# A change to a kernel

A Trainium2 kernel in Tile. Each change is traced through the code before it is run; then its result is given, and at the end why.

## The inputs

From the reference program:

~~~python
D_MODEL = 1024
BATCH = 1
SEQ = 128
DEPTH = 2
DEC_BATCH = 1
DEC_SEQ = 256
PAST_LEN = 128
GRID_W = 64
HEAD_DIM = 128
A_HEADS = 4
A_DK = 128
A_DV = 128
SHORT_CONV = 5
DELTA_CHUNK = 64
B_Q_HEADS = 4
B_KV_HEADS = 2
WINDOW = 128
ATTN_BLOCK = 128
C_HEADS = 4
C_DK = 128
C_DV = 256
GATE_RANK = 16
GATE_NORM = 16.0
GLA_CHUNK = 16
D_FF = 2816
ROPE_THETA = 10000.0
EPS = 1e-6
N_MOD = 9
N_EVEN = (DEPTH + 1) // 2
N_ODD = DEPTH // 2
EVEN_SIZES = (2 * A_HEADS * A_DK + A_HEADS * A_DV, A_HEADS * A_DV, 2 * A_HEADS, 2 * A_HEADS,
              B_Q_HEADS * HEAD_DIM, B_KV_HEADS * HEAD_DIM, B_KV_HEADS * HEAD_DIM)
EVEN_IN = sum(EVEN_SIZES)
EVEN_MIX = A_HEADS * A_DV + B_Q_HEADS * HEAD_DIM
ODD_SIZES = (C_HEADS * C_DK, C_HEADS * C_DK, C_HEADS * C_DV, C_HEADS * C_DV, 2 * GATE_RANK)
ODD_IN = sum(ODD_SIZES)
ODD_MIX = C_HEADS * C_DV
F32 = jnp.float32
kernel_name = 'hybrid_diffusion_deltanet_swa_gla_step'
~~~

The reference program's inputs, by name, type and shape:

~~~text
x_prompt: float32 [1, 128, 1024]
x_sample: float32 [1, 256, 1024]
state_delta: float32 [1, 1, 2, 4, 128, 128]
cache_k: float32 [1, 1, 128, 2, 128]
cache_v: float32 [1, 1, 128, 2, 128]
state_gla: float32 [1, 1, 2, 4, 128, 256]
c: float32 [1, 1024]
c_ctx: float32 [1024]
norm_g: float32 [2, 3, 1024]
ada_w: float32 [2, 1024, 9216]
ada_b: float32 [2, 9216]
ffn_w_gu: float32 [2, 2, 1024, 5632]
ffn_w_down: float32 [2, 2, 2816, 1024]
even_w_in: float32 [1, 1024, 3088]
even_conv: float32 [1, 5, 1536]
even_a_log: float32 [1, 2, 4]
even_dt_bias: float32 [1, 2, 4]
even_onorm: float32 [1, 128]
even_sink: float32 [1, 4]
even_w_out: float32 [1, 1024, 1024]
odd_w_in: float32 [1, 1024, 3104]
odd_w_gate: float32 [1, 2, 16, 512]
odd_gate_bias: float32 [1, 2, 512]
odd_onorm: float32 [1, 256]
odd_w_out: float32 [1, 1024, 1024]
final_g: float32 [1024]
~~~

## The kernel

This version passes the check below. Parts that the changes do not touch are left out, as marked.

~~~python
from contextlib import ExitStack
from itertools import chain
import concourse.bass as bass
import concourse.tile as tile
from concourse import mybir
from concourse._compat import with_exitstack
F32 = mybir.dt.float32
F32R = mybir.dt.float32r
BF16 = mybir.dt.bfloat16
U32 = mybir.dt.uint32
AF = mybir.ActivationFunctionType
ALU = mybir.AluOpType
AX = mybir.AxisListType
PSUM = bass.MemoryType.PSUM
D = 1024
KD = 8
NP = 128
NS = 256
T = NP + NS
TC = T + 2
NF = 22
EPS = 1e-6
STREAMS = ((0, 0, NP), (1, NP, T))
class Net:
    def __init__(self, ctx, tc, a):
        self.ctx, self.tc, self.nc, self.a = ctx, tc, tc.nc, a
        pool = lambda name, bufs, **kw: ctx.enter_context(tc.tile_pool(name=name, bufs=bufs, **kw))
        self.const = pool("const", 1)
        self.ring = pool("ring", 3)
        self.adar = pool("adar", 2)
        self.keep = pool("keep", 1)
        self.dram = pool("dram", 1, space=bass.MemoryType.DRAM)
        self.small = pool("small", 2)
        self.tmp = pool("tmp", 2)
        self.acc = pool("acc", 3, space=PSUM)
        self.ps = pool("ps", 4, space=PSUM)
        self.pa = pool("pa", 1, space=PSUM)
        self.n = 0
        self.setup()
    def name(self, s):
        self.n += 1
        return f"{s}{self.n}"
    def setup(self):
        nc, a = self.nc, self.a
        self.x = self.keep.tile([128, KD, T], F32, tag="x", name="x")
        self.hh = self.keep.tile([128, KD, TC], F32R, name="hh")
        self.hl = self.keep.tile([128, KD, TC], F32R, name="hl")
        self.mod = self.keep.tile([128, 144, 2], F32, name="mod")
        self.ssum = self.keep.tile([128, T], F32, name="ssum")
        self.rb = self.keep.tile([128, TC], F32, name="rb")
        cond = self.const.tile([128, KD, 2], F32, name="cond")
        nc.sync.dma_start(cond, a["cond"])
        self.cs = self.const.tile([128, KD, 32], F32, name="cs")
        nc.vector.memset(self.cs, 0.0)
        nc.scalar.activation(self.cs[:, :, 0:2], cond, AF.Silu)
        self.vec = self.const.tile([128, 7, KD], F32, name="vec")
        nc.sync.dma_start(self.vec, a["vec"])
        self.adab = self.const.tile([128, 144], F32, name="adab")
        nc.sync.dma_start(self.adab, a["adab"])
        self.ident = self.const.tile([128, 128], F32, name="ident")
        nc.sync.dma_start(self.ident, a["ident"])
        self.ones = self.const.tile([128, 128], F32, name="ones")
        nc.vector.memset(self.ones, 1.0)
        nc.vector.memset(self.rb[:, T:TC], 1.0)
    def spill(self):
        self.xd = self.dram.tile([128, KD, T], F32, tag="xd", name=self.name("xd"))
        for k in range(0, KD, 4):
            self.nc.sync.dma_start(self.xd[:, k:k + 4], self.x[:, k:k + 4])
        return self.keep.tile([128, KD * T], F32, tag="x", name=self.name("hold"))
    def unspill(self):
        self.x = self.keep.tile([128, KD, T], F32, tag="x", name=self.name("x"))
        for k in range(0, KD, 2):
            self.nc.sync.dma_start(self.x[:, k:k + 2], self.xd[:, k:k + 2])
    def ada(self, c, pool=None):
        nc = self.nc
        ps = self.pa.tile([128, 512], F32, tag="pa", name=self.name("ada"))
        for k in range(KD):
            for gg in range(2):
                w = (pool or self.adar).tile([128, 1024], F32, tag="aw", name=self.name("aw"))
                nc.sync.dma_start(w, self.a["adaw"][c, k, gg])
                for g in range(2):
                    lo = 64 * gg + 32 * g
                    nc.tensor.matmul(ps[lo:lo + 32], self.cs[:, k, :], w[:, 512 * g:512 * g + 512],
                                     start=k == 0, stop=k == KD - 1)
            if k < KD - 1:
                yield
        sb = self.adar.tile([128, 1024], F32, tag="aw", name=self.name("adasb"))[:, 0:512]
        nc.scalar.copy(sb, ps)
        pt = self.pa.tile([128, 512], F32, tag="pa", name=self.name("adat"))
        for t in range(4):
            nc.tensor.transpose(pt[:, 128 * t:128 * t + 128], sb[:, 128 * t:128 * t + 128], self.ident)
        sl = slice(16 * c, 16 * c + 16)
        nc.vector.tensor_tensor(
            self.mod[:, sl, :].rearrange("p (g t) s -> p g t s", g=4),
            pt.rearrange("p (t g s) -> p g t s", t=4, g=4)[:, :, :, 0:2],
            self.adab[:, sl].rearrange("p (g t) -> p g t", g=4).unsqueeze(3).to_broadcast([128, 4, 4, 2]), op=ALU.add)
        yield
    def m(self, l, i):
        i = KD * (9 * l + i)
        return self.mod[:, i:i + KD, :]
    def split_w(self, src, n, to=None):
        nc = self.nc
        w = self.ring.tile([128, 1024], F32, tag="w", bufs=3, name=self.name("w"))
        nc.sync.dma_start(w[:, 0:n], src)
        wh, wl = to or [self.ring.tile([128, 1024], F32R, tag=t, bufs=2, name=self.name(t)) for t in ("wh", "wl")]
        nc.scalar.copy(wh[:, 0:n], w[:, 0:n])
        nc.vector.tensor_tensor(wl[:, 0:n], w[:, 0:n], wh[:, 0:n].bitcast(F32), op=ALU.subtract)
        return wh, wl
    def split(self, hi, lo, src):
        self.nc.scalar.copy(hi, src)
        self.nc.vector.tensor_tensor(lo, src, hi.bitcast(F32), op=ALU.subtract)
    def products(self, out, w, xh, xl, nk, m, first, last, k0=0):
        wh, wl = w
        for k in range(nk):
            sl = slice(k * m, k * m + m)
            for i, (s, mv) in enumerate(((wl, xh), (wh, xl), (wh, xh))):
                self.nc.tensor.matmul(out, s[:, sl], mv[:, k0 + k], start=first and k == 0 and i == 0,
                                      stop=last and k == nk - 1 and i == 2)
    def proj(self, src, m=128):
        w = src if isinstance(src, tuple) else self.split_w(src, KD * m)
        p = self.acc.tile([128, 512], F32, tag="acc", name=self.name("acc"))
        self.products(p[0:m, 0:TC], w, self.hh, self.hl, KD, m, True, True)
        return p[0:m, 0:TC]
    def scaled(self, p, t=None):
        if t is None:
            t = self.tmp.tile([128, TC], F32, tag="tg", name=self.name("tg"))
        m = p.shape[0]
        self.nc.vector.tensor_tensor(t[0:m], p, self.rb[0:m], op=ALU.mult)
        return t
    def proj_to(self, dst, src):
        t = self.scaled(self.proj(src))
        for s, lo, hi in STREAMS:
            self.nc.scalar.activation(dst[:, lo:hi], t[:, lo:hi], AF.Identity, bias=t[:, T + s:T + s + 1])
    def bank(self, tag="ps"):
        if tag == "pa":
            return self.pa.tile([128, 512], F32, tag="pa", name=self.name("pa"))
        if tag == "acc":
            return self.acc.tile([128, 512], F32, tag="acc", name=self.name("acc"))
        return self.ps.tile([128, 512], F32, tag=tag, name=self.name(tag))
    def out_proj(self, src, mh, ml, gate, after=None, early={}):
        for mm in range(4):
            w = early.get(mm) or self.split_w(src[mm], 1024)
            for i in range(2):
                p = self.bank("acc")
                wi = tuple(t[:, 512 * i:512 * i + 512] for t in w)
                self.products(p[:, 0:T], wi, mh, ml, 4, 128, True, True)
                self.residual(p, 2 * mm + i, gate)
                if after:
                    after(2 * mm + i)
    def begin_norm(self, l, i, shift, scale):
        nc = self.nc
        self.gs = self.small.tile([128, KD, 2], F32, tag="gs", name=self.name("gs"))
        nc.vector.scalar_tensor_tensor(self.gs, self.m(l, scale), 1.0,
                                       self.vec[:, 3 * l + i, :].unsqueeze(2).to_broadcast([128, KD, 2]),
                                       op0=ALU.add, op1=ALU.mult)
        self.split(self.hh[:, :, T:TC], self.hl[:, :, T:TC], self.m(l, shift))
    def norm_tile(self, k, square=True):
        nc = self.nc
        for s, lo, hi in STREAMS:
            nc.scalar.activation(self.hh[:, k, lo:hi], self.x[:, k, lo:hi], AF.Copy, scale=self.gs[:, k, s:s + 1])
        for s, lo, hi in STREAMS:
            nc.vector.scalar_tensor_tensor(self.hl[:, k, lo:hi], self.x[:, k, lo:hi], self.gs[:, k, s:s + 1],
                                           self.hh[:, k, lo:hi].bitcast(F32), op0=ALU.mult, op1=ALU.subtract)
        if square:
            self.square_tile(k)
    def rsqrt(self, v):
        nc = self.nc
        shape = list(v.shape)
        r = self.small.tile(shape, F32, tag="rsq_r", name=self.name("rsq"))
        t = self.small.tile(shape, F32, tag="rsq_t", name=self.name("rsq"))
        nc.scalar.activation(t, v, AF.Sqrt)
        nc.vector.reciprocal(r, t)
        nc.vector.tensor_tensor(t, r, r, op=ALU.mult)
        nc.vector.tensor_tensor(t, t, v, op=ALU.mult)
        nc.vector.tensor_scalar(t, t, -0.5, 1.5, op0=ALU.mult, op1=ALU.add)
        nc.vector.tensor_tensor(r, r, t, op=ALU.mult)
        return r
    def square_tile(self, k):
        nc = self.nc
        if k == 0:
            nc.scalar.activation(self.ssum, self.x[:, k], AF.Square)
            return
        sq = self.tmp.tile([128, T], F32, tag="sq", name=self.name("sq"))
        nc.scalar.activation(sq, self.x[:, k], AF.Square)
        if k < KD - 1:
            nc.vector.tensor_tensor(self.ssum, self.ssum, sq, op=ALU.add)
        else:
            self.sq = sq
    def end_norm(self):
        nc = self.nc
        p = self.ps.tile([128, 512], F32, tag="ps", name=self.name("ss"))
        for b in range(3):
            for i, q in enumerate((self.ssum, self.sq)):
                nc.tensor.matmul(p[:, b:b + 1], q[:, 128 * b:128 * b + 128], self.ones[:, 0:1], start=i == 0, stop=i == 1)
        v = self.small.tile([128, 3], F32, tag="sv", name=self.name("sv"))
        nc.vector.tensor_scalar(v, p[:, 0:3], 1.0 / D, EPS, op0=ALU.mult, op1=ALU.add)
        rs = self.rsqrt(v)
        dg = self.tmp.tile([128, 3, 128], F32, tag="sq", name=self.name("dg"))
        for b in range(3):
            nc.vector.tensor_scalar(dg[:, b], self.ident, rs[:, b:b + 1], None, op0=ALU.mult)
        p = self.ps.tile([128, 512], F32, tag="ps", name=self.name("rb"))
        nc.tensor.matmul(p[:, 0:T], self.ones, dg, start=True, stop=True)
        nc.scalar.copy(self.rb[:, 0:T], p[:, 0:T])
    def residual(self, p, k, gate, y_only=False):
        nc = self.nc
        for s, lo, hi in STREAMS:
            nc.vector.scalar_tensor_tensor(self.x[:, k, lo:hi], p[:, lo:hi], gate[:, k, s:s + 1],
                                           self.x[:, k, lo:hi], op0=ALU.mult, op1=ALU.add)
    def ffn(self, f, l, gate, after, side=iter(())):
        nc = self.nc
        hg = self.small.tile([128, KD, 2], F32, tag="hg", name=self.name("hg"))
        with self.tc.tile_pool(name=self.name("ffn"), bufs=1) as pool:
            ah = pool.tile([128, NF // 2, T], F32R, name=self.name("ah"))
            al = pool.tile([128, NF // 2, T], F32R, name=self.name("al"))
            work = lambda tag, n: pool.tile([128, n], F32, tag=tag, bufs=2, name=self.name(tag))
            for half in range(2):
                for jj in range(NF // 2):
                    j = half * (NF // 2) + jj
                    pg = self.proj(self.a["wgu"][f, 2 * j])
                    tg = self.scaled(pg)
                    sg = work("sg", T)
                    for s, lo, hi in STREAMS:
                        nc.scalar.activation(sg[:, lo:hi], tg[:, lo:hi], AF.Silu, bias=tg[:, T + s:T + s + 1])
                    pu = self.proj(self.a["wgu"][f, 2 * j + 1])
                    tu = self.scaled(pu, work("tu", TC))
                    a32 = work("a32", T)
                    for s, lo, hi in STREAMS:
                        nc.vector.scalar_tensor_tensor(a32[:, lo:hi], tu[:, lo:hi], tu[:, T + s:T + s + 1],
                                                       sg[:, lo:hi], op0=ALU.add, op1=ALU.mult)
                    self.split(ah[:, jj], al[:, jj], a32)
                    next(side, None)
                if half == 0:
                    nc.vector.tensor_scalar(hg, self.m(l, gate), 0.5, None, op0=ALU.mult)
                else:
                    after(None)
                for m in range(KD):
                    p = self.acc.tile([128, 512], F32, tag="acc", name=self.name("acc"))
                    for c0, c1 in ((0, 6), (6, 11)):
                        w = self.split_w(self.a["wdn"][f, half, m, :, c0:c1], (c1 - c0) * 128)
                        self.products(p[:, 0:T], w, ah, al, c1 - c0, 128, c0 == 0, c1 == 11, k0=c0)
                    self.residual(p, m, hg)
                    next(side, None)
                    if half == 1:
                        after(m)
    def norm_after(self, l, i, shift, scale):
        def f(m):
            if m is None:
                self.begin_norm(l, i, shift, scale)
            else:
                self.norm_tile(m)
                if m == KD - 1:
                    self.end_norm()
        return f
class Even:
    def __init__(self, n, o, late, after):
        self.n, self.o, self.late = n, o, late
        self.nc, self.a = n.nc, n.a
        self.after = after
    def t(self, shape, tag, bufs=1, dt=F32):
        return self.pool.tile(shape, dt, tag=tag, bufs=bufs, name=self.n.name(tag))
    def tl(self, shape, tag, bufs, dt=F32):
        return self.late.tile(shape, dt, tag=tag, bufs=bufs, name=self.n.name(tag))
    def weights(self):
        self.early = {}
        for j, tag, bufs in ((0, "LA", 6), (1, "LA", 6), (2, "LA", 6), (8, "XT", 2), (9, "BR", 2)):
            to = tuple(self.tl([128, 1024], tag, bufs, F32R) for _ in range(2))
            self.early[j] = self.n.split_w(self.a["evw"][j], 1024, to=to)
            yield
    def run(self, side):
        with self.n.tc.tile_pool(name="even", bufs=1) as self.pool:
            self.steps(side)
    def steps(self, side):
        n, a = self.n, self.a
# ... lines 274 to 288 left out
        self.attention_inputs(1)
        for d, b in ((0, 1), (1, 2), (0, 2), (1, 1)):
            self.group(d, b)
        on = [self.normed(b) for b in range(3)]
        self.attention(0)
        self.attention(1)
        gate = n.m(0, 5)
        n.unspill()
        n.out_proj(a["evo"][1], self.mh, self.ml, gate)
        self.mh = self.t([128, 4, T], "mh", dt=F32R)
        self.ml = self.t([128, 4, T], "ml", dt=F32R)
        n.nc.scalar.activation(self.gate, self.gate, AF.Silu)
        for b in range(3):
            self.merge(b, on[b])
        for _ in side:
            pass
        self.after(None)
        n.out_proj(a["evo"][0], self.mh, self.ml, gate, self.after)
    def load(self):
        n, nc, a = self.n, self.nc, self.a
# ... lines 309 to 314 left out
        nc.sync.dma_start(self.tri, a["tri"])
        self.lev = self.t([128, 2, 2, 128], "lev", dt=BF16)
        nc.sync.dma_start(self.lev, a["lev"])
        self.bd = self.t([128, 128], "bd", dt=BF16)
        nc.sync.dma_start(self.bd, a["bd"])
        self.cm = self.t([128, 5, 16], "cm")
        nc.sync.dma_start(self.cm, a["cm"])
        row = [self.t([128, 12, 128], "mh"), self.t([128, 4, 128], "ml")]
        nc.sync.dma_start(row[0], a["row"][:, 0:12])
        nc.sync.dma_start(row[1], a["row"][:, 12:16])
# ... lines 325 to 327 left out
    def project(self, blocks):
# ... lines 329 to 336 left out
        for j in blocks:
            t = n.scaled(n.proj(self.early.get(j) or a["evw"][j]))
            c = self.qk[:, j // 2, j % 2] if j < 8 else self.v[:, j - 8]
            for s, lo, hi in STREAMS:
                nc.scalar.activation(c[:, lo + 2 + 2 * s:hi + 2 + 2 * s], t[:, lo:hi], AF.Identity,
                                     bias=t[:, T + s:T + s + 1])
            if j < 8:
                self.conv(j)
    def conv(self, j):
        n, nc = self.n, self.nc
        c = self.qk[:, j // 2, j % 2] if j < 8 else self.v[:, j - 8]
        r = n.tmp.tile([128, TC], F32, tag="xg", name=n.name("cv"))
        nc.scalar.activation(r, c[:, 0:TC], AF.Copy, scale=self.convw[:, j, 0:1])
        for i in range(1, 5):
            nc.vector.scalar_tensor_tensor(r, c[:, i:i + TC], self.convw[:, j, i:i + 1], r, op0=ALU.mult, op1=ALU.add)
        nc.scalar.activation(c[:, 0:TC], r, AF.Silu)
    def write_strength(self):
        n, nc, a = self.n, self.nc, self.a
        t = n.scaled(n.proj(a["evba"], 16))
        ba = n.tmp.tile([16, T], F32, tag="sq", name=n.name("ba"))
        for s, lo, hi in STREAMS:
            nc.scalar.activation(ba[:, lo:hi], t[0:16, lo:hi], AF.Identity, bias=t[0:16, T + s:T + s + 1])
        p = n.bank()
        for b in range(3):
            nc.tensor.transpose(p[:, 16 * b:16 * b + 16], ba[:, 128 * b:128 * b + 128], n.ident[0:16, 0:16])
        self.ba = self.t([128, 3, 16], "ban")
        nc.vector.tensor_copy(self.ba, p[:, 0:48].rearrange("p (b c) -> p b c", b=3))
    def scalars(self):
        n, nc = self.n, self.nc
        sc = lambda name: self.t([128, 3, 8], name)
        bc = lambda v: v.unsqueeze(1).to_broadcast([128, 3, 8])
        V = nc.vector
        beta = sc("beta")
        nc.scalar.activation(beta, self.ba[:, :, 0:8], AF.Exp, scale=-1.0)
        V.tensor_scalar(beta, beta, 1.0, None, op0=ALU.add)
        V.reciprocal(beta, beta)
        x = sc("gx")
        V.tensor_tensor(x, self.ba[:, :, 8:16], bc(self.dtb), op=ALU.add)
        e = sc("ge")
        nc.scalar.activation(e, x, AF.Abs)
        nc.scalar.activation(e, e, AF.Exp, scale=-1.0)
        y = sc("gy")
        V.tensor_scalar(y, e, 2.0, None, op0=ALU.add)
        V.reciprocal(y, y)
        V.tensor_tensor(y, y, e, op=ALU.mult)
        y2 = sc("gy2")
        V.tensor_tensor(y2, y, y, op=ALU.mult)
        p = sc("gp")
        V.tensor_scalar(p, y2, 1.0 / 17, None, op0=ALU.mult)
        for i in range(15, 1, -2):
            V.scalar_tensor_tensor(p, p, 1.0 / i, y2, op0=ALU.add, op1=ALU.mult)
        V.scalar_tensor_tensor(p, p, 1.0, y, op0=ALU.add, op1=ALU.mult)
        V.tensor_scalar(x, x, 0.0, None, op0=ALU.max)
        V.scalar_tensor_tensor(p, p, 2.0, x, op0=ALU.mult, op1=ALU.add)
        ea = self.t([128, 8], "ea")
        nc.scalar.activation(ea, self.alog, AF.Exp)
        g = self.g = sc("g")
        V.scalar_tensor_tensor(g, p, -1.0, bc(ea), op0=ALU.mult, op1=ALU.mult)
        ps = n.bank()
        for d in range(2):
            nc.tensor.matmul(ps[:, 12 * d:12 * d + 12], self.tri[:, d], g[:, :, 4 * d:4 * d + 4], start=True, stop=True)
        nc.tensor.matmul(ps[:, 24:48], n.ones, g.rearrange("p b c -> p (b c)"), start=True, stop=True)
        gc = self.gc = sc("gc")
        V.tensor_copy(gc.rearrange("p b (d h) -> p d b h", d=2),
                      ps[:, 0:24].rearrange("p (d b h) -> p d b h", d=2, b=3))
        ngc = self.ngc = sc("ngc")
        V.tensor_scalar(ngc, gc, -1.0, None, op0=ALU.mult)
        gt = sc("gt")
        V.tensor_copy(gt, ps[:, 24:48].rearrange("p (b c) -> p b c", b=3))
        egc, self.ekd, self.egt = sc("egc"), sc("ekd"), sc("egt")
        self.egc = egc
        V.tensor_tensor(self.ekd, gt, gc, op=ALU.subtract)
        nc.scalar.activation(self.ekd, self.ekd, AF.Exp)
        nc.scalar.activation(egc, gc, AF.Exp)
        nc.scalar.activation(self.egt, gt, AF.Exp)
        ps = n.bank()
        for h in range(4):
            for z in range(2):
                sq = n.tmp.tile([128, TC], F32, tag="xg", name=n.name("sqk"))
                nc.scalar.activation(sq, self.qk[:, h, z, 0:TC], AF.Square)
                for b in range(3):
                    i = z * 12 + b * 4 + h
                    nc.tensor.matmul(ps[:, i:i + 1], sq[:, self.col(b)], n.ones[:, 0:1], start=True, stop=True)
        r2 = self.t([128, 24], "r2")
        V.tensor_scalar(r2, ps[:, 0:24], EPS, None, op0=ALU.add)
        self.qeps = self.t([128, 3, 4], "qeps")
        V.tensor_scalar(self.qeps.rearrange("p b h -> p (b h)"), r2[:, 12:24], 128 * EPS, None, op0=ALU.mult)
        r1 = n.rsqrt(r2[:, 0:12])
        V.tensor_tensor(r2[:, 0:12], r1, r1, op=ALU.mult)
        self.br, self.br2, self.nbe = sc("br"), sc("br2"), sc("nbe")
        hb = lambda v: v.rearrange("p (b h) -> p b h", b=3).unsqueeze(2).to_broadcast([128, 3, 2, 4])
        dd = lambda v: v.rearrange("p b (d h) -> p b d h", d=2)
        V.tensor_tensor(dd(self.br), dd(beta), hb(r1), op=ALU.mult)
        V.tensor_tensor(dd(self.br2), dd(beta), hb(r2[:, 0:12]), op=ALU.mult)
        V.scalar_tensor_tensor(self.nbe, self.br2, -1.0, egc, op0=ALU.mult, op1=ALU.mult)
    def col(self, b):
        lo = (0, 130, 258)[b]
        return slice(lo, lo + 128)
    def prepare(self, b):
        n, nc = self.n, self.nc
        V = nc.vector
# ... lines 438 to 441 left out
        for hp in range(2):
            p = n.bank()
            for i in range(2):
                h = 2 * hp + i
                nc.tensor.matmul(p[:, 256 * i:256 * i + 256], self.qk[:, h, 0, c], self.qk[:, h, :, c],
                                 start=True, stop=True)
            pk.append(p.rearrange("p (h z c) -> p h z c", h=2, z=2))
        for d in range(2):
            gr = n.bank().rearrange("p (h c) -> p h c", h=4)
            for h in range(4):
                nc.tensor.matmul(gr[:, h], self.g[:, b, 4 * d + h:4 * d + h + 1].to_broadcast([128, 128]),
                                 self.tri[:, d], start=True, stop=True)
            LA = self.tl([128, 2, 4, 128], "LA", 6)
            L, A = self.L[d, b], self.A[d, b] = LA[:, 0], LA[:, 1]
# ... lines 456 to 464 left out
    def solve(self):
        n, nc = self.n, self.nc
        V = nc.vector
        Lc = self.t([128, 2, 12, 16], "asc", bufs=2)
        X = self.X16 = self.t([128, 2, 12, 16], "X16")
        V.tensor_copy(X.rearrange("p d m c -> p (d m) c"), self.cm[:, 4].unsqueeze(1).to_broadcast([128, 24, 16]))
        for d in range(2):
            c32 = n.tmp.tile([128, 12, 32], F32, tag="xg", name=n.name("c32"))
# ... lines 473 to 476 left out
            hi = n.tmp.tile([128, 12, 16], F32, tag="sq", name=n.name("hi"))
# ... lines 478 to 481 left out
        def span(t, k, w):
            lo = k if w == 1 else 0
            return bass.AP(t.tensor, t.offset + lo, [list(t.ap[0]), [192 + 15 - k - lo, 2], [16, 12],
                                                     [0 if w == 1 else 1, k + 1]])
        for k in range(15):
# ... lines 487 to 493 left out
            u = n.tmp.tile([128, 2, 12, 16], F32, tag="sq", name=n.name("u"))
# ... lines 495 to 497 left out
    def group(self, d, b):
        n, nc = self.n, self.nc
        V = nc.vector
        c = self.col(b)
        L, A = self.L[d, b], self.A[d, b]
        bank4 = lambda: n.bank().rearrange("p (h c) -> p h c", h=4)
        four = lambda v: v.unsqueeze(1).to_broadcast([128, 4, 128])
        XX = self.tl([128, 2, 4, 128], "XT", 2)
        X, XT = XX[:, 0], XX[:, 1]
        BR = self.tl([128, 2, 4, 128], "BR", 2)
        B, R = BR[:, 0], BR[:, 1]
# ... lines 509 to 529 left out
        first, last = slice(0, 64), slice(64, 128)
# ... lines 531 to 545 left out
        S = self.S[:, d]
        if b:
# ... lines 548 to 550 left out
            for h in range(4):
                V.scalar_tensor_tensor(R[:, h], p[:, h], self.nbe[:, b, 4 * d + h:4 * d + h + 1], R[:, h],
                                       op0=ALU.mult, op1=ALU.add)
        p = bank4()
        for h in range(4):
            nc.tensor.matmul(p[:, h], XT[:, h], R[:, h], start=True, stop=True)
        W = self.t([128, 4, 128], "W", bufs=2)
        nc.scalar.copy(W, p)
        p = bank4()
        for h in range(4):
            nc.tensor.matmul(p[:, h], A[:, h], W[:, h], start=True, stop=True)
        o = self.ob.get(b)
        if o is None:
            o = self.ob[b] = self.t([128, 4, 128], f"ob{b}")
            nc.scalar.copy(o, p)
        else:
            V.tensor_tensor(o, p, o, op=ALU.add)
        if b:
            p = bank4()
            for h in range(4):
                nc.tensor.matmul(p[:, h], self.qk[:, h, 1, c], S[:, h], start=True, stop=True)
            for h in range(4):
                V.scalar_tensor_tensor(o[:, h], p[:, h], self.egc[:, b, 4 * d + h:4 * d + h + 1], o[:, h],
                                       op0=ALU.mult, op1=ALU.add)
        if b == 0 or b == 1 + d:
            p = bank4()
# ... lines 577 to 579 left out
            for h in range(4):
                nc.scalar.activation(kd[:, h], p[:, h], AF.Copy, scale=self.ekd[:, b, 4 * d + h:4 * d + h + 1])
            p = bank4()
            for h in range(4):
                nc.tensor.matmul(p[:, h], kd[:, h], W[:, h], start=True, stop=True)
            if b:
                for h in range(4):
                    V.scalar_tensor_tensor(S[:, h], S[:, h], self.egt[:, b, 4 * d + h:4 * d + h + 1], p[:, h],
                                           op0=ALU.mult, op1=ALU.add)
            else:
                so = B
                nc.scalar.copy(so, p)
                nc.sync.dma_start(self.o["sdel"][d], so)
    def normed(self, b):
        n, nc = self.n, self.nc
        o = self.ob[b]
        ss = self.t([128, 4], "oss", bufs=2)
        junk = self.t([128, 128], "junk")
        for h in range(4):
            nc.scalar.activation(junk, o[:, h], AF.Square, accum_out=ss[:, h:h + 1])
        nc.vector.scalar_tensor_tensor(ss, ss, 1.0 / 128, self.qeps[:, b], op0=ALU.mult, op1=ALU.add)
        r = n.rsqrt(ss)
        for h in range(4):
            nc.vector.tensor_scalar(o[:, h], o[:, h], r[:, h:h + 1], None, op0=ALU.mult)
        return o
    def attention_inputs(self, g):
        n, nc, a = self.n, self.nc, self.a
        V = nc.vector
        if g == 0:
# ... lines 609 to 612 left out
            nc.sync.dma_start(self.perm, a["perm"])
            self.am = self.t([128, 2, 384], "am", dt=BF16)
            nc.sync.dma_start(self.am, a["am"])
            self.ck = self.t([128, 2, 128], "ck")
# ... lines 617 to 625 left out
        vT = n.tmp.tile([128, T], F32, tag="xg", name=n.name("avT"))
        n.proj_to(vT, a["evw"][13 + 4 * g])
        p = n.bank("acc")
        for b in range(3):
            nc.tensor.transpose(p[:, 128 * b:128 * b + 128], vT[:, 128 * b:128 * b + 128], n.ident)
# ... lines 631 to 638 left out
        for dst, src in ((kr, kT[:, NP:T]), (qr[:, 0], qT[:, 0, NP:T]), (qr[:, 1], qT[:, 1, NP:T])):
            p = n.bank("acc")
            nc.tensor.matmul(p[:, 0:NS], self.perm, src, start=True, stop=True)
            rs = n.tmp.tile([128, NS], F32, tag="xg", name=n.name("rs"))
            V.tensor_tensor(rs, p[:, 0:NS], self.rope[:, 1], op=ALU.mult)
# ... lines 644 to 646 left out
    def attention(self, g):
        n, nc = self.n, self.nc
        V = nc.vector
# ... lines 650 to 653 left out
        scale = 128 ** -0.5
        for b in range(3):
            tok = slice(128 * b, 128 * b + 128)
            for i in range(2):
# ... lines 658 to 662 left out
                P = self.t([128, 384], "asc", bufs=2)
# ... lines 664 to 684 left out
                PT = self.t([128, 384], "aPT", bufs=2)
# ... lines 686 to 689 left out
    def gates(self):
        n, nc, a = self.n, self.nc, self.a
        self.gate = self.t([128, 4, T], "gate")
        for h in range(4):
            n.proj_to(self.gate[:, h], a["evw"][20 + h])
    def merge(self, b, on):
        n, nc = self.n, self.nc
        p = n.bank().rearrange("p (h c) -> p h c", h=4)
        tok = slice(128 * b, 128 * b + 128)
        for h in range(4):
            nc.tensor.transpose(p[:, h], on[:, h], n.ident)
        m = self.t([128, 4, 128], "W", bufs=2)
        nc.vector.scalar_tensor_tensor(m, p, self.onorm, self.gate[:, :, tok], op0=ALU.mult, op1=ALU.mult)
        n.split(self.mh[:, :, tok], self.ml[:, :, tok], m)
class Odd:
    def __init__(self, n, o, late, after):
        self.n, self.o, self.late = n, o, late
        self.nc, self.a = n.nc, n.a
        self.after = after
    def t(self, shape, tag, bufs=1, dt=F32):
        return self.pool.tile(shape, dt, tag=tag, bufs=bufs, name=self.n.name(tag))
    def tl(self, shape, tag, dt=F32):
        return self.late.tile(shape, dt, tag=tag, bufs=1, name=self.n.name(tag))
    def weights(self):
        self.early = {}
        halves = [t[:, 1024 * i:1024 * i + 1024] for tag, k in (("Q", 2), ("S1", 2), ("vn", 3), ("mhl", 3))
                  for t in [self.tl([128, 1024 * k], tag, F32R)] for i in range(k)]
        for j in range(len(halves) // 2):
            self.early[j] = self.n.split_w(self.a["odw"][j], 1024, to=(halves[2 * j], halves[2 * j + 1]))
            yield
    def run(self, side):
        with self.n.tc.tile_pool(name="odd", bufs=1) as self.pool:
            self.steps(side)
    def steps(self, side):
        n = self.n
        self.load()
# ... lines 726 to 733 left out
        for _ in scores:
            pass
        gate = n.m(1, 5)
        self.operands(1)
        for _ in side:
# ... lines 739 to 745 left out
        n.out_proj(self.a["odo"][1], self.mh[1], self.ml[1], gate, self.after, early)
    def operands(self, half):
        if half == 0:
            m = self.tl([128, 2, 4, T], "mhl", F32R)
            self.mh, self.ml = [m[:, 0]], [m[:, 1]]
        else:
            self.mh.append(self.t([128, 4, T], "G0", dt=F32R))
            self.ml.append(self.t([128, 4, T], "G1", dt=F32R))
        g = self.gate[half]
        self.nc.scalar.activation(g, g, AF.Silu)
        for b in range(3):
            self.output(half, b)
    def load(self):
        n, nc, a = self.n, self.nc, self.a
        self.tri = self.t([128, 2, 128], "tri")
        nc.sync.dma_start(self.tri, a["tri"])
        self.pair = self.t([128, 6, 32], "pair", dt=U32)
        nc.sync.dma_start(self.pair, a["pair"])
        self.onorm = self.t([128, 2], "onorm")
        nc.sync.dma_start(self.onorm, a["odn"])
        self.S = self.t([128, 2, 4, 256], "S")
        nc.sync.dma_start(self.S, a["sgla"])
    def decays(self):
# ... lines 769 to 774 left out
        for s, lo, hi in STREAMS:
# ... lines 776 to 783 left out
        for d, b in groups:
# ... lines 785 to 788 left out
            if b == 0:
                E = self.t([128, 3, 512], "D", bufs=2)
# ... lines 791 to 806 left out
    def project(self):
        n, a = self.n, self.a
        self.kq = self.t([128, 2, 4, T], "kq")
        self.k, self.q = self.kq[:, 0], self.kq[:, 1]
        for j in range(8):
            n.proj_to(self.kq[:, j % 2, j // 2], self.early.get(j) or a["odw"][j])
    def scores(self, half):
        n, nc = self.n, self.nc
        V = nc.vector
        if half == 0:
            self.A = self.t([128, 3, 4, 128], "A")
        W = 2 * T
# ... lines 819 to 826 left out
        def diag(ZK, ZQ):
            pv = n.bank()[:, 0:192].rearrange("p (m c) -> p m c", m=6)
            for h in range(2):
                for b in range(3):
                    for z in range(4):
                        lo = T * h + 128 * b + 32 * z
                        nc.tensor.matmul(pv[32 * z:32 * z + 32, 3 * h + b], ZK[:, lo:lo + 32], ZQ[:, lo:lo + 32],
                                         start=True, stop=True)
            return pv
        for li, s in enumerate((64, 32, 16, 8, 4, 2, 1)):
            m = W // (2 * s)
            E = self.t([128, 2, W], "D", bufs=2)
            DK, DQ = E[:, 0], E[:, 1]
# ... lines 840 to 847 left out
            else:
                nc.scalar.activation(DQ, DQ, AF.Exp, scale=1.0 / 16)
                V.tensor_tensor(DQ, DQ, q, op=ALU.mult)
                DK = k
# ... lines 852 to 871 left out
    def values(self, side):
        n, nc, a = self.n, self.nc, self.a
        self.vn = self.tl([128, 3, 1024], "vn")
        for j in range(8):
            vT = n.tmp.tile([128, T], F32, tag="xg", name=n.name("vT"))
            n.proj_to(vT, a["odw"][8 + j])
            p = n.bank("acc")
            for b in range(3):
                nc.tensor.transpose(p[:, 128 * b:128 * b + 128], vT[:, 128 * b:128 * b + 128], n.ident)
            nc.scalar.copy(self.vn[:, :, 128 * j:128 * j + 128], p[:, 0:T].rearrange("p (b c) -> p b c", b=3))
            next(side, None)
    def states(self):
        n, nc = self.n, self.nc
        V = nc.vector
        S = self.S
        self.Q = self.tl([128, 4, 2, 2, 128], "Q")
        for d in range(2):
            Q = self.Q[:, :, d]
# ... lines 890 to 894 left out
        for d, b in ((0, 0), (1, 0), (0, 1), (1, 2)):
            tok = slice(128 * b, 128 * b + 128)
            K = self.t([128, 4, 128], "u", bufs=2)
# ... lines 898 to 904 left out
            KN = self.t([128, 4, 128], "KN", bufs=2)
            nc.scalar.copy(KN, p)
            for hp in range(2):
# ... lines 908 to 916 left out
                else:
                    so = self.t([128, 2, 256], "u", bufs=2)
                    nc.scalar.copy(so, p)
                    nc.sync.dma_start(self.o["sgla"][d, :, 2 * hp:2 * hp + 2], so)
    def gates(self, half, side):
        n, nc, a = self.n, self.nc, self.a
        if half == 0:
            self.gate = [self.t([128, 4, T], tag) for tag in ("gate", "gate1")]
        for j in range(4):
            n.proj_to(self.gate[half][:, j], a["odw"][16 + 4 * half + j])
            next(side, None)
    def output(self, half, b):
        n, nc = self.n, self.nc
        V = nc.vector
# ... lines 931 to 946 left out
        for i in range(2):
            nc.scalar.activation(o[:, i], p[:, i], AF.Copy, scale=r[:, i:i + 1])
        p = n.bank().rearrange("p (e i c) -> p e i c", e=2, i=2)
        for i in range(2):
# ... lines 951 to 953 left out
        mv = m.rearrange("p (i e) c -> p e i c", e=2)
        gv = self.gate[half][:, :, tok].rearrange("p (i e) c -> p e i c", e=2)
        for e in range(2):
            V.scalar_tensor_tensor(mv[:, e], p[:, e], self.onorm[:, e:e + 1], gv[:, e], op0=ALU.mult, op1=ALU.mult)
        n.split(self.mh[half][:, :, tok], self.ml[half][:, :, tok], m)
@with_exitstack
def tile_kernel(ctx: ExitStack, tc: tile.TileContext, a: dict, o: dict, stop=None):
    nc = tc.nc
    n = Net(ctx, tc, a)
    def dump():
        nc.sync.dma_start(o["dbg"], n.x)
    for k in range(0, KD, 4):
        nc.sync.dma_start(n.x[:, k:k + 4], a["x"][:, k:k + 4])
    for k in range(KD):
        n.square_tile(k)
    n.end_norm()
    with tc.tile_pool(name="start", bufs=14) as start:
        for c in {"even": range(3), "odd": (0, 5, 6, 7)}.get(stop, (0,)):
            for _ in n.ada(c, start):
                pass
    n.begin_norm(0, *((1, 3, 4) if stop == "even" else (0, 0, 1)))
    for k in range(KD):
        n.norm_tile(k, square=False)
    if stop == "odd":
        n.begin_norm(1, 1, 3, 4)
        for k in range(KD):
            n.norm_tile(k, square=False)
        with tc.tile_pool(name="odd_late", bufs=1) as late:
            odd = Odd(n, o, late, n.norm_after(1, 2, 6, 7))
            for _ in odd.weights():
                pass
            odd.run(n.ada(8))
        return dump()
    ada = lambda *cs: chain(*(n.ada(c) for c in cs))
    with tc.tile_pool(name="even_late", bufs=1) as late:
        even = Even(n, o, late, n.norm_after(0, 2, 6, 7))
        if stop != "even":
            n.ffn(0, 0, 2, n.norm_after(0, 1, 3, 4), chain(ada(1, 2), even.weights()))
            if stop == "ffn1":
                return dump()
        else:
            for _ in even.weights():
                pass
        even.run(ada(3, 4))
    if stop in ("even", "l0m"):
        return dump()
    n.ffn(1, 0, 8, n.norm_after(1, 0, 0, 1), ada(5))
    with tc.tile_pool(name="odd_late", bufs=1) as late:
        odd = Odd(n, o, late, n.norm_after(1, 2, 6, 7))
        n.ffn(2, 1, 2, n.norm_after(1, 1, 3, 4), chain(ada(6, 7), odd.weights()))
        odd.run(ada(8))
    n.ffn(3, 1, 8, lambda m: None if m is None else n.square_tile(m))
    n.end_norm()
    for k in range(KD):
        y = n.tmp.tile([128, T], F32, tag="xg", name=n.name("y"))
        nc.vector.scalar_tensor_tensor(y, n.x[:, k], n.vec[:, 6, k:k + 1], n.rb[:, 0:T], op0=ALU.mult, op1=ALU.mult)
        nc.sync.dma_start(o["y"][:, k], y)
def constants():
    import numpy as np
    f32 = np.float32
    a = {}
    p, c = np.meshgrid(np.arange(128), np.arange(128), indexing="ij")
    a["ident"] = np.eye(128, dtype=f32)
    a["tri"] = np.stack([p <= c, p >= c], axis=1).astype(f32)
    bf16 = mybir.dt.np(BF16)
    up = [(p // (2 * s) == c // (2 * s)) & (p // s % 2 == 0) & (c // s % 2 == 1) for s in (16, 32)]
    up = np.stack(up, axis=0)
    a["lev"] = np.stack([up.transpose(1, 0, 2), up.transpose(2, 0, 1)], axis=1).astype(bf16)
    a["bd"] = (p // 16 == c // 16).astype(bf16)
    r16, c16 = p[:, 0:16] % 16, c[:, 0:16]
    low = p[:, 0:16] % 32 < 16
    a["cm"] = np.stack([(c16 < r16) & low, (c16 < r16) & ~low, (c16 > r16) & low, (c16 > r16) & ~low, c16 == r16],
                       axis=1).astype(f32)
    a["row"] = ((p // 16 == c // 16)[:, None, :] & ((p % 16)[:, 0:1, None] == np.arange(16)[None, :, None])).astype(f32)
    am = np.zeros((128, 2, 384), f32)
    am[:, 0, 128:256] = np.where(c <= p, 0, -1e30)
    am[:, 1, 0:128] = np.where(c >= p, 0, -1e30)
    a["am"] = am.astype(bf16)
    j, i = p[:, 0:32] % 32, c[:, 0:32]
    a["pair"] = np.stack([(j // (2 * s) == i // (2 * s)) & (j // s != i // s) for s in (16, 8, 4, 2, 1)]
                         + [j == i], axis=1).astype(np.uint32)
    t = np.arange(NS)
    inv = (f32(10000.0) ** (-np.arange(32, dtype=f32) / f32(32))).astype(f32)
    ch = np.arange(128)
    pos = np.where((ch < 64)[:, None], (t // 64)[None, :], (t % 64)[None, :]).astype(f32)
    ang = (pos * inv[ch % 32][:, None]).astype(f32)
    sign = np.where(ch % 64 < 32, -1, 1).astype(f32)[:, None]
    a["rope"] = np.stack([np.cos(ang), np.sin(ang) * sign], axis=1).astype(f32)
    a["perm"] = (p == (c ^ 32)).astype(f32)
    return a
def layouts(i):
    import numpy as np
# ... lines 1046 to 1049 left out
    a["cond"] = f(np.stack([i["c_ctx"].reshape(D), i["c"].reshape(D)], axis=-1).reshape(KD, 128, 2).transpose(1, 0, 2))
    vec = np.concatenate([i["norm_g"].reshape(6, D), i["final_g"].reshape(1, D)], axis=0)
    a["vec"] = f(vec.reshape(7, KD, 128).transpose(2, 0, 1))
    a["adab"] = f(i["ada_b"].reshape(144, 128).T)
    a["adaw"] = f(i["ada_w"].transpose(1, 0, 2).reshape(KD, 128, 9, 2, 1024).transpose(2, 0, 3, 1, 4))
    a.update(constants())
    a["wgu"] = f(i["ffn_w_gu"].reshape(4, KD, 128, 2, NF, 128).transpose(0, 4, 3, 2, 1, 5)).reshape(4, 2 * NF, 128, KD * 128)
# ... lines 1057 to 1092 left out
_OUTS = {"y": (128, KD, T), "sdel": (2, 128, 4, 128), "ck": (2, 128, 128), "cv": (2, 128, 128), "sgla": (2, 128, 4, 256)}
def kernel(**inputs):
# ... lines 1095 to 1100 left out
    for name, v in data.items():
        arrays[f"in_{name}_dram"] = _np.ascontiguousarray(v)
        a[name] = nc.dram_tensor(f"in_{name}_dram", v.shape, mybir.dt.from_np(v.dtype), kind="ExternalInput").ap()
    for name, shape in _OUTS.items():
        o[name] = nc.dram_tensor(f"out_{name}_dram", shape, F32, kind="ExternalOutput").ap()
# ... lines 1106 to 1117 left out
~~~

## The check

Each version is built for the chip and then run in the instruction-level simulator with its race detector on. The run must end, and the outputs must be finite and agree with the reference within bounds. A version can fail by a data race, a semaphore race, a deadlock, NaN or inf, wrong values, a read of memory that it has not written, or a refusal by the build. The simulator fills memory that was never written with NaN and refuses most reads of bytes that still belong to an earlier tile. Tile gives a tile its slot at its first write; tiles of one tag take their slots in the order in which the code first writes them, while other ready work may be reordered; a deadlock over slots is found when the kernel is built.

## Change 1, to the kernel above

~~~diff
--- before.py
+++ after.py
@@ -53,6 +53,10 @@
         self.cs = self.const.tile([128, KD, 32], F32, name="cs")
         nc.vector.memset(self.cs, 0.0)
         nc.scalar.activation(self.cs[:, :, 0:2], cond, AF.Silu)
+        self.pick = self.const.tile([128, 2, 32], F32, name="pick")
+        nc.vector.memset(self.pick, 0.0)
+        for s in range(2):
+            nc.vector.memset(self.pick[:, s, s:s + 1], 1.0)
         self.vec = self.const.tile([128, 7, KD], F32, name="vec")
         nc.sync.dma_start(self.vec, a["vec"])
         self.adab = self.const.tile([128, 144], F32, name="adab")
@@ -84,6 +88,10 @@
                                      start=k == 0, stop=k == KD - 1)
             if k < KD - 1:
                 yield
+        self.ada_end(c, ps)
+        yield
+    def ada_end(self, c, ps):
+        nc = self.nc
         sb = self.adar.tile([128, 1024], F32, tag="aw", name=self.name("adasb"))[:, 0:512]
         nc.scalar.copy(sb, ps)
         pt = self.pa.tile([128, 512], F32, tag="pa", name=self.name("adat"))
@@ -94,6 +102,26 @@
             self.mod[:, sl, :].rearrange("p (g t) s -> p g t s", g=4),
             pt.rearrange("p (t g s) -> p g t s", t=4, g=4)[:, :, :, 0:2],
             self.adab[:, sl].rearrange("p (g t) -> p g t", g=4).unsqueeze(3).to_broadcast([128, 4, 4, 2]), op=ALU.add)
+    def ada_rows(self, c, pool):
+        nc = self.nc
+        acc = [pool.tile([128, 2048], F32, tag=f"acc{s}", bufs=1, name=self.name("acc")) for s in range(2)]
+        for k in range(KD):
+            for gg in range(2):
+                w = self.adar.tile([128, 1024], F32, tag="aw", name=self.name("aw"))
+                nc.sync.dma_start(w, self.a["adaw"][c, k, gg])
+                for s in range(2):
+                    t, cs = acc[s][:, 1024 * gg:1024 * gg + 1024], self.cs[:, k, s:s + 1]
+                    if k == 0:
+                        nc.vector.tensor_scalar(t, w, cs, None, op0=ALU.mult)
+                    else:
+                        nc.vector.scalar_tensor_tensor(t, w, cs, t, op0=ALU.mult, op1=ALU.add)
+                    yield
+        ps = self.pa.tile([128, 512], F32, tag="pa", name=self.name("ada"))
+        for s in range(2):
+            for g in range(4):
+                nc.tensor.matmul(ps[32 * g:32 * g + 32], self.pick[:, s], acc[s][:, 512 * g:512 * g + 512],
+                                 start=s == 0, stop=s == 1)
+        self.ada_end(c, ps)
         yield
     def m(self, l, i):
         i = KD * (9 * l + i)
@@ -108,7 +136,7 @@
         return wh, wl
     def split(self, hi, lo, src):
         self.nc.scalar.copy(hi, src)
-        self.nc.vector.tensor_tensor(lo, src, hi.bitcast(F32), op=ALU.subtract)
+        return self.nc.vector.tensor_tensor(lo, src, hi.bitcast(F32), op=ALU.subtract)
     def products(self, out, w, xh, xl, nk, m, first, last, k0=0):
         wh, wl = w
         for k in range(nk):
@@ -186,7 +214,10 @@
             nc.vector.tensor_tensor(self.ssum, self.ssum, sq, op=ALU.add)
         else:
             self.sq = sq
-    def end_norm(self):
+    def preload(self, func):
+        t = self.small.tile([128, 1], F32, tag="pre", name=self.name("pre"))
+        self.nc.scalar.activation(t, self.ones[:, 0:1], func)
+    def end_norm(self, last=False):
         nc = self.nc
         p = self.ps.tile([128, 512], F32, tag="ps", name=self.name("ss"))
         for b in range(3):
@@ -200,19 +231,23 @@
             nc.vector.tensor_scalar(dg[:, b], self.ident, rs[:, b:b + 1], None, op0=ALU.mult)
         p = self.ps.tile([128, 512], F32, tag="ps", name=self.name("rb"))
         nc.tensor.matmul(p[:, 0:T], self.ones, dg, start=True, stop=True)
+        if last:
+            return p[:, 0:T]
         nc.scalar.copy(self.rb[:, 0:T], p[:, 0:T])
     def residual(self, p, k, gate, y_only=False):
         nc = self.nc
         for s, lo, hi in STREAMS:
-            nc.vector.scalar_tensor_tensor(self.x[:, k, lo:hi], p[:, lo:hi], gate[:, k, s:s + 1],
-                                           self.x[:, k, lo:hi], op0=ALU.mult, op1=ALU.add)
-    def ffn(self, f, l, gate, after, side=iter(())):
+            i = nc.vector.scalar_tensor_tensor(self.x[:, k, lo:hi], p[:, lo:hi], gate[:, k, s:s + 1],
+                                               self.x[:, k, lo:hi], op0=ALU.mult, op1=ALU.add)
+        return i
+    def ffn(self, f, l, gate, after, side=iter(()), rows=None, skip=0):
         nc = self.nc
         hg = self.small.tile([128, KD, 2], F32, tag="hg", name=self.name("hg"))
         with self.tc.tile_pool(name=self.name("ffn"), bufs=1) as pool:
             ah = pool.tile([128, NF // 2, T], F32R, name=self.name("ah"))
             al = pool.tile([128, NF // 2, T], F32R, name=self.name("al"))
             work = lambda tag, n: pool.tile([128, n], F32, tag=tag, bufs=2, name=self.name(tag))
+            rows = iter(()) if rows is None else chain(range(skip), self.ada_rows(rows, pool))
             for half in range(2):
                 for jj in range(NF // 2):
                     j = half * (NF // 2) + jj
@@ -227,8 +262,11 @@
                     for s, lo, hi in STREAMS:
                         nc.vector.scalar_tensor_tensor(a32[:, lo:hi], tu[:, lo:hi], tu[:, T + s:T + s + 1],
                                                        sg[:, lo:hi], op0=ALU.add, op1=ALU.mult)
-                    self.split(ah[:, jj], al[:, jj], a32)
+                    last = self.split(ah[:, jj], al[:, jj], a32)
                     next(side, None)
+                    with self.tc.issue_after(last.ins):
+                        for _ in range(2):
+                            next(rows, None)
                 if half == 0:
                     nc.vector.tensor_scalar(hg, self.m(l, gate), 0.5, None, op0=ALU.mult)
                 else:
@@ -238,7 +276,10 @@
                     for c0, c1 in ((0, 6), (6, 11)):
                         w = self.split_w(self.a["wdn"][f, half, m, :, c0:c1], (c1 - c0) * 128)
                         self.products(p[:, 0:T], w, ah, al, c1 - c0, 128, c0 == 0, c1 == 11, k0=c0)
-                    self.residual(p, m, hg)
+                    last = self.residual(p, m, hg)
+                    if half == 0:
+                        with self.tc.issue_after(last.ins):
+                            next(rows, None)
                     next(side, None)
                     if half == 1:
                         after(m)
@@ -295,8 +336,8 @@
         gate = n.m(0, 5)
         n.unspill()
         n.out_proj(a["evo"][1], self.mh, self.ml, gate)
-        self.mh = self.t([128, 4, T], "mh", dt=F32R)
-        self.ml = self.t([128, 4, T], "ml", dt=F32R)
+        self.mh = self.t([128, 4, T], "mh2", dt=F32R)
+        self.ml = self.t([128, 4, T], "v", dt=F32R)
         n.nc.scalar.activation(self.gate, self.gate, AF.Silu)
         for b in range(3):
             self.merge(b, on[b])
@@ -401,9 +442,9 @@
                       ps[:, 0:24].rearrange("p (d b h) -> p d b h", d=2, b=3))
         ngc = self.ngc = sc("ngc")
         V.tensor_scalar(ngc, gc, -1.0, None, op0=ALU.mult)
-        gt = sc("gt")
+        gt = sc("ge")
         V.tensor_copy(gt, ps[:, 24:48].rearrange("p (b c) -> p b c", b=3))
-        egc, self.ekd, self.egt = sc("egc"), sc("ekd"), sc("egt")
+        egc, self.ekd, self.egt = sc("gx"), sc("gy"), sc("gy2")
         self.egc = egc
         V.tensor_tensor(self.ekd, gt, gc, op=ALU.subtract)
         nc.scalar.activation(self.ekd, self.ekd, AF.Exp)
@@ -594,7 +635,7 @@
         n, nc = self.n, self.nc
         o = self.ob[b]
         ss = self.t([128, 4], "oss", bufs=2)
-        junk = self.t([128, 128], "junk")
+        junk = n.tmp.tile([128, 128], F32, tag="sq", name=n.name("junk"))
         for h in range(4):
             nc.scalar.activation(junk, o[:, h], AF.Square, accum_out=ss[:, h:h + 1])
         nc.vector.scalar_tensor_tensor(ss, ss, 1.0 / 128, self.qeps[:, b], op0=ALU.mult, op1=ALU.add)
@@ -988,7 +1029,7 @@
     with tc.tile_pool(name="even_late", bufs=1) as late:
         even = Even(n, o, late, n.norm_after(0, 2, 6, 7))
         if stop != "even":
-            n.ffn(0, 0, 2, n.norm_after(0, 1, 3, 4), chain(ada(1, 2), even.weights()))
+            n.ffn(0, 0, 2, n.norm_after(0, 1, 3, 4), chain(ada(1), even.weights()), 2, 18)
             if stop == "ffn1":
                 return dump()
         else:
@@ -997,17 +1038,23 @@
         even.run(ada(3, 4))
     if stop in ("even", "l0m"):
         return dump()
-    n.ffn(1, 0, 8, n.norm_after(1, 0, 0, 1), ada(5))
+    n.ffn(1, 0, 8, n.norm_after(1, 0, 0, 1), chain(range(26), ada(6)), rows=5)
     with tc.tile_pool(name="odd_late", bufs=1) as late:
         odd = Odd(n, o, late, n.norm_after(1, 2, 6, 7))
-        n.ffn(2, 1, 2, n.norm_after(1, 1, 3, 4), chain(ada(6, 7), odd.weights()))
+        n.ffn(2, 1, 2, n.norm_after(1, 1, 3, 4), chain(range(6), odd.weights()), 7)
         odd.run(ada(8))
-    n.ffn(3, 1, 8, lambda m: None if m is None else n.square_tile(m))
-    n.end_norm()
-    for k in range(KD):
-        y = n.tmp.tile([128, T], F32, tag="xg", name=n.name("y"))
-        nc.vector.scalar_tensor_tensor(y, n.x[:, k], n.vec[:, 6, k:k + 1], n.rb[:, 0:T], op0=ALU.mult, op1=ALU.mult)
-        nc.sync.dma_start(o["y"][:, k], y)
+    def final(m):
+        if m is None:
+            n.preload(AF.Sqrt)
+        else:
+            n.square_tile(m)
+            nc.scalar.activation(n.x[:, m], n.x[:, m], AF.Copy, scale=n.vec[:, 6, m:m + 1])
+    n.ffn(3, 1, 8, final)
+    rb = n.end_norm(last=True)
+    for k in range(0, KD, 2):
+        y = n.x[:, k:k + 2]
+        nc.vector.tensor_tensor(y, y, rb.unsqueeze(1).to_broadcast([128, 2, T]), op=ALU.mult)
+        nc.sync.dma_start(o["y"][:, k:k + 2], y)
 def constants():
     import numpy as np
     f32 = np.float32
~~~

### Trace

**Step 1. The diff in order.**
- `setup`: new const tile `pick` [128,2,32], 256 B per partition, and three memsets.
- `ada`: its tail moves to `ada_end` (`aw` slot, `pa` bank, `self.mod`).
- `ada_rows`: tags `acc0` and `acc1` [128,2048] in the ffn pool, `aw` tiles, VectorE accumulation, one `pa` bank.
- `split` and `residual` return their last VectorE instruction.
- `preload`: tag `pre` in `small`. `end_norm(last)` returns a PSUM view.
- `ffn`: arguments `rows` and `skip`, with calls under `issue_after`.
- `Even.steps`: second `mh`/`ml` move to tags `mh2` and `v`.
- `scalars`: `gt`, `egc`, `ekd`, `egt` take tags `ge`, `gx`, `gy`, `gy2`. `junk` moves to `tmp` tag `sq`.
- `tile_kernel`: ada chunks 2, 5, 7 go to rows, 6 moves to ffn 1, and the final norm scales `x` in place and multiplies from PSUM.

**Step 2. Arithmetic of `ada_rows`.** Do its rows land where `ada` put them? `ada` wrote `lo = 64 * gg + 32 * g` from columns `512 * g` of half `gg`, so quadrant 2gg+g holds global columns 512(2gg+g). The new code stores half `gg` at `1024 * gg` and quadrant `g` reads `512 * g:512 * g + 512`; for g=3 that is 1536:2048, half 1, columns 512:1024. Same place. `pick[:, s]` has ones only in column s, so row 32g+s gets the sum over partitions of `acc[s]` and other rows get zero. `ada_end` reads only `[:, :, :, 0:2]` after transposing. The values agree.

**Step 3. First writes there.** At k=0 gg=0 and gg=1, `tensor_scalar(t, w, cs, ...)` writes both 1024-column halves of each acc; k=1..7 add. `cs` comes from `self.cs`, filled in `setup`. `pick` is zeroed whole, then [.,0,0] and [.,1,1] are set to 1. Nothing is read unwritten.

**Step 4. PSUM flags.** The s loop is outer: four groups open in one bank with `start=s == 0`. The Trainium skill's page on PSUM says a first matmul clears bits over the bank times the quadrants it writes, and that groups in different quadrants are independent. Each output is exactly one quadrant. At s=1 the bits in quadrant g remain set, so it adds. Each output is 512 fp32, one bank. Closed.

**Step 5. Trip counts.** `ada_rows` needs 8·2·2 = 32 nexts plus one for the tail: 33. An ffn gives 22 + 8 in half 0 and 22 in half 1: 52.
- ffn 0: 18+33 = 51. `after(None)` follows next 52 and calls `begin_norm(0,1,3,4)`, which reads `m(0,4)` in chunk 2. The tail runs at next 51, in jj=10 of half 1, just before. One spare.
- ffn 1: 33. `m(1,1)` and then `m(1,2)` are in chunk 5; ready in half 1, jj=1.
- ffn 2: 33, chunk 7 gives `m(1,5)` and `m(1,6)`, read only in `odd.run`.

**Step 6. Side counts.** An ffn offers 38 side nexts. ffn 0: `ada(1)` takes 8, and `m(0,2)` is read after 11; `even.weights` takes 5 more, total 13. ffn 1: 26+8 = 34, so chunk 6 is finished and `m(1,3)`, `m(1,4)` are ready in ffn 2. ffn 2: 6+5 = 11. Chunks 3, 4 and 8 keep their places. Chunks 0..8 are all covered.

**Step 7. Can the single `pa` slot lock?** In ffn 0 `ada(1)` ends at side next 8 (jj=7), while rows start at next 19 (jj=9). In ffn 1 the rows' tail is at half 1 jj=1, and `ada(6)` starts at side next 27, half 1 jj=7. Ffn 2 has no ada on the side. Two chunks never hold `pa` together. Inside `ada_end` the first tile's last reader, `nc.scalar.copy(sb, ps)`, precedes the transposes into the second. No cycle.

**Step 8. `aw` slots and the issue edges.** Each `w` is read by two VectorE operations in adjacent nexts, then released; the DMA two tiles later depends on earlier VectorE work only. `issue_after(last.ins)` adds edges from an earlier VectorE instruction to later ones, so every edge points forward in program order. No edge can close a loop. Whether the returned object carries `.ins` is a matter of the builder; the name fits its interface.

**Step 9. Space in the ffn.** Accumulators add 16384 B. Const about 3.2 KB, ring 28672, `aw` 8192, keep 41224, tmp about 9.2 KB, small under 1 KB: near 91.5 KB. The ffn pool is 33792 + 9232 + 16384 = 59408. The late pool is 40960. Sum about 192 KB in decimal against about 208 KiB. More than 20000 B are left.

**Step 10. Space in the even pool.** `mh2` adds 6144 B if the tag is new; `pick` and `pre` add about 320. Given back: four [128,3,8] tiles, 384 B, and `junk`, 512 B. Much of that pool is in left-out lines, so its total cannot be formed. This remains open, and those small savings hint that room is limited.

**Step 11. Tag `v`.** The new `ml` is first written in `merge` through `n.split`, after the groups, `normed` and both attentions in program order. The earlier owner of `v` appears to be `self.v`, though its allocation is left out. Among printed lines it is last touched by projection and `conv`; group's own reads lie in omitted lines, before this. The old `mh`/`ml` stay intact for `out_proj(evo[1])`. Nothing printed reads `self.v` after `merge`.

**Step 12. Scalars tags.** `e` is last read in `V.tensor_tensor(y, y, e, ...)`; `gt` is written later. `y2` is last read in the `range(15, 1, -2)` loop, `y` in the `1.0, y` line, `x` in the `2.0, x` line. All precede the writes of `egt`, `ekd`, `egc`. The old names are not read again in that function. Sound.

**Step 13. `junk` in `sq`.** It is 512 B in a 1536 B slot, write-only. Could it evict a live `self.sq`? `self.sq` is read in `end_norm` directly after tile 7's square, outside `normed`. It cannot.

**Step 14. The final norm.** `residual` updates x[m], `square_tile(m)` reads it, then the ScalarE copy scales in place by `vec[:, 6, m]`. The square sees the unscaled value because the tile history orders the overwrite after the read. `ssum` and `self.sq` hold every tile for `end_norm`. The product is x·g·rb, the old formula. `rb` is PSUM and `y` is SBUF: one PSUM tensor input, which VectorE allows; the shape is [128,2,384] on each side. No later `ps` tile takes the bank. Stores go in pairs 0,2,4,6, covering all eight.

**Step 15. `preload`.** It reads `ones[:, 0:1]`, written in `setup`, and its result has no reader. That is harmless.

**Step 16. Weighing.** No fault follows from the printed lines. The riskiest new access is the read of `m(0,4)` in `begin_norm` after ffn 0, with one next to spare; 18+33 = 51 against 52 closes it. What remains is the even pool's room and the unseen use of tag `v`. The forecast is that the version passes, with a build refusal for space the likeliest alternative.

Verdict before the run: it passes the check (chance of passing: 83 in 100).

### Result

The version passed the check.

## Why change 1 passed

A near version deadlocked:

~~~text
DeadlockException: Deadlock detected!
Tile ada1265_7275 (needed by I-7276, InstMatmult from kernel.py::122) is waiting for a slot of tag 'pa' of pool 'pa' (bufs=1); all of that tag's slots are held by ada1233_7098.
Tile wh1478_8563 (needed by I-8565, InstTensorCopy from kernel.py::134) is waiting for a slot of tag 'wh' of pool 'ring' (bufs=2); all of that tag's slots are held by wh1463_8483, wh1469_8519.
Tile w1496_8675 (needed by I-8676, InstDMACopy from kernel.py::132) is waiting for a slot of tag 'w' of pool 'ring' (bufs=3); all of that tag's slots are held by w1477_8561, w1483_8597, w1490_8639.
[cut]
~~~

From that version to this one:

~~~diff
--- before.py
+++ after.py
@@ -1030,5 +1030,5 @@
         even = Even(n, o, late, n.norm_after(0, 2, 6, 7))
         if stop != "even":
-            n.ffn(0, 0, 2, n.norm_after(0, 1, 3, 4), chain(ada(1, 2), even.weights()))
+            n.ffn(0, 0, 2, n.norm_after(0, 1, 3, 4), chain(ada(1), even.weights()), 2, 18)
             if stop == "ffn1":
                 return dump()
@@ -1039,5 +1039,5 @@
     if stop in ("even", "l0m"):
         return dump()
-    n.ffn(1, 0, 8, n.norm_after(1, 0, 0, 1), chain(range(18), ada(6)), rows=5)
+    n.ffn(1, 0, 8, n.norm_after(1, 0, 0, 1), chain(range(26), ada(6)), rows=5)
     with tc.tile_pool(name="odd_late", bufs=1) as late:
         odd = Odd(n, o, late, n.norm_after(1, 2, 6, 7))
~~~

The place most likely to break was the single `pa` slot (`pool("pa", 1, ...)`), which `ada` and the tail of `ada_rows` share in `ffn` 1. An `ada` chunk takes the slot at its first matmul and keeps it through eight side nexts.

Rows take 2·11 + 8 = 30 nexts in half 0. Their tail, next 33, falls at half 1, jj=1. With `chain(range(26), ada(6))`, chunk 6 starts at side next 27 (half 1, jj=7) and ends at 34, inside the 38 available. The two uses of `pa` are apart.

In the near version `range(18)` starts `ada(6)` at side next 19, half 0, m=7. It is unfinished when the rows' tail asks for `pa` at jj=1. The message says this: `ada1265_7275`, needed by an `InstMatmult`, waits for `pa` held by `ada1233_7098`. Counting names from m=7 to that tail gives exactly 32. The holder's remaining matmuls come later in program order and read `aw` tiles placed after the tail's `adasb` tile, which has the same tag. Tiles of one tag are first written in order, and `adasb` is written only after the tail's matmuls, so the slot is never released. The `wh` and `w` waits are likely consequences.

The rule, from the code and the message: a tag with one slot can deadlock the build when a second tile's first write is placed before the first tile's last use.

On a chip. No chip run of this version is shown, and a pass in the simulator leaves that open.

The trace in hindsight. Step 7 decided it: the rows' tail at jj=1, `ada(6)` from side next 27, "Two chunks never hold `pa` together". The recounted numbers agree: 33 row nexts, 52 offered, 38 side nexts, 59408 B in the ffn pool.

Step 8's "No edge can close a loop" holds only given step 7, since a slot wait can depend on later instructions, as the near version shows. Step 16 named `m(0,4)` as the riskiest access, while the near version broke at `pa`.

Steps 10 and 11 rested on left-out lines. The pass settles for the build and simulator that the even pool fits and that tag `v` is free by then.

To carry over. When generators interleaved into one instruction stream share a tag with one slot, count the trip at which each takes the slot and the trip of its last use, and check that these spans do not overlap.
